# A change to a kernel

A Trainium2 kernel in Tile. Each change is traced through the code before it is run; then its result is given, and at the end why.

## The inputs

From the reference program:

~~~python
D_MODEL = 1024
BATCH = 1
SEQ = 128
DEPTH = 1
DEC_BATCH = 1
DEC_SEQ = 2048
PAST_LEN = 128
GRID_W = 64
W_BR = 512
N_BRANCH = 3
H_A = 4
DK = 128
DV = 128
CONV_K = 3
DELTA_CHUNK = 64
G_B = 4
CH_B = W_BR // G_B
CHUNK_B = 128
G_C = 4
CH_C = W_BR // G_C
N_IN = 3 * W_BR + 4 * H_A + 6 * W_BR + N_BRANCH * D_MODEL
EPS = 1e-6
kernel_name = 'hybrid_delta_sgu_fourier_flow_step'
_drawn_inputs = setup_inputs
def setup_inputs(seed: int = 0) -> dict:
    key = jax.random.key(seed)
    ks = jax.random.split(key, 24)
    nrm = lambda k, s: jax.random.normal(k, s, jnp.float32)
    dt = jnp.exp(jax.random.uniform(ks[8], (DEPTH, 2, H_A), jnp.float32) * (np.log(0.1) - np.log(0.001)) + np.log(0.001))
    return {
        'x_prompt': nrm(ks[0], (BATCH, SEQ, D_MODEL)),
        'x_sample': nrm(ks[1], (DEC_BATCH, DEC_SEQ, D_MODEL)),
        'state_delta': 0.5 * nrm(ks[2], (DEC_BATCH, DEPTH, 2, H_A, DK, DV)),
        'c': nrm(ks[3], (DEC_BATCH, D_MODEL)),
        'c_ctx': nrm(ks[4], (D_MODEL,)),
        'ln_g': 1.0 + 0.05 * nrm(ks[5], (DEPTH, D_MODEL)),
        'w_ada': 0.5 * D_MODEL ** -0.5 * nrm(ks[6], (DEPTH, D_MODEL, 3 * D_MODEL)),
        'b_ada': 0.02 * nrm(ks[7], (DEPTH, 3 * D_MODEL)),
        'w_in': D_MODEL ** -0.5 * nrm(ks[9], (DEPTH, D_MODEL, N_IN)),
        'conv_w': CONV_K ** -0.5 * nrm(ks[10], (DEPTH, CONV_K, 3 * W_BR)),
        'a_log': jnp.log(jax.random.uniform(ks[11], (DEPTH, 2, H_A), jnp.float32, 1.0, 16.0)),
        'dt_bias': dt + jnp.log(-jnp.expm1(-dt)),
        'o_norm_g': 1.0 + 0.05 * nrm(ks[12], (DEPTH, DV)),
        'sgu_norm_g': 1.0 + 0.05 * nrm(ks[13], (DEPTH, W_BR)),
        'w_spatial': CHUNK_B ** -0.5 * nrm(ks[14], (DEPTH, G_B, CHUNK_B, CHUNK_B)),
        'b_spatial': 1.0 + 0.02 * nrm(ks[15], (DEPTH, G_B, CHUNK_B)),
        'w_branch': W_BR ** -0.5 * nrm(ks[16], (DEPTH, N_BRANCH, W_BR, D_MODEL)),
        'w_out': D_MODEL ** -0.5 * nrm(ks[17], (DEPTH, D_MODEL, D_MODEL)),
        'final_g': 1.0 + 0.05 * nrm(ks[18], (D_MODEL,)),
    }
def setup_inputs(seed=0):
    import zlib
    import numpy as np
    out = dict(_drawn_inputs(seed))
    spreads = {}
    factors = {'state_delta': 4.312, 'o_norm_g': 8.0, 'sgu_norm_g': 8.0, 'b_spatial': 8.0}
    for name, (base, spread) in spreads.items():
        noise = np.random.default_rng([zlib.crc32(name.encode()), seed]).standard_normal(out[name].shape)
        drawn = base * np.exp(spread * noise) if base else spread * noise
        out[name] = __import__('jax').numpy.asarray(drawn.astype(out[name].dtype))
    for name, factor in factors.items():
        out[name] = (out[name] * factor).astype(out[name].dtype)
    return out
~~~

## The kernel

This version passes the check below. Parts that the changes do not touch are left out, as marked.

~~~python
import math
from contextlib import ExitStack
import numpy as np
import concourse.bass as bass
import concourse.tile as tile
from concourse import mybir
from concourse._compat import with_exitstack
F32 = mybir.dt.float32
F16 = mybir.dt.float16
I32 = mybir.dt.int32
BF16 = mybir.dt.bfloat16
AF = mybir.ActivationFunctionType
ALU = mybir.AluOpType
PSUM = bass.MemoryType.PSUM
DRAM = bass.MemoryType.DRAM
AX = mybir.AxisListType
P = 128
D = 1024
KT = 8
NS = 2048
NP = 128
NTOK = NS + NP
NCH = NTOK // P
H = 4
WB = 512
EPS = 1e-6
C_QKV, C_BD, C_ZA, C_U, C_V, C_ZB, C_XC, C_ZC, C_G = 0, 1536, 1552, 2064, 2576, 3088, 3600, 4112, 4624
QUOTA = 1.6
SCAN = 1.39
MT = 0.015
XB = 4
AD = (0, 2, 4, 6)
CQ = 545
FS = 4096.0
TBS = [(0, 512), (512, 512), (1024, 512), (1536, 512), (2048, 128)]
_CONSTS = [
# ... lines 37 to 41 left out
_COFF = {}
# ... lines 43 to 46 left out
_CW = _n
_CF = _COFF["dft2"][0]
# ... lines 49 to 69 left out
    for n_, (kind, k) in enumerate(planes):
# ... lines 71 to 84 left out
    def bd(ms):
        m = np.zeros((P, P))
        for n_, x in enumerate(ms):
            m[n_ * 32:(n_ + 1) * 32, n_ * 32:(n_ + 1) * 32] = x
        return m
# ... lines 90 to 98 left out
def hybrid_flow_kernel(ctx: ExitStack, tc: tile.TileContext, x_prompt, x_sample, state_delta, c, c_ctx, ln_g, w_ada,
# ... lines 100 to 102 left out
    V, A, G, PE, SY = nc.vector, nc.scalar, nc.gpsimd, nc.tensor, nc.sync
    uid, rot = [0], [0]
    def nm(s):
        uid[0] += 1
        return f"{s}_{uid[0]}"
    def pool(stack, name, bufs, **kw):
        return stack.enter_context(tc.tile_pool(name=name, bufs=bufs, **kw))
    def sb(pl, shape, tag, dt=F32, bufs=None):
        kw = {} if bufs is None else {"bufs": bufs}
        return pl.tile(list(shape), dt, tag=tag, name=nm(tag), **kw)
    cp = pool(ctx, "cp", 1)
    xnp = pool(ctx, "xnp", 1)
    wp = pool(ctx, "wp", 2)
    drp = pool(ctx, "drp", 1, space=DRAM)
    ps_mm = pool(ctx, "ps_mm", 3, space=PSUM)
    ps_d = [pool(ctx, f"ps_d{i}", 1, space=PSUM) for i in range(3)]
    ps_chain, ps_lev, ps_out = ps_d
    ps_x = pool(ctx, "ps_x", 2, space=PSUM)
    ep = pool(ctx, "ep", 2)
    def bank(pl, shape, tag="b"):
        if pl is ps_d:
            rot[0] += 1
            pl = ps_d[rot[0] % 3]
        return pl.tile(list(shape), F32, tag=tag, name=nm(tag))
    def dram(name, shape, dt=F32):
        return drp.tile(list(shape), dt, tag=name, name=name)
# ... lines 129 to 132 left out
    K = {n_: cst[:, a:b] for n_, (a, b) in _COFF.items() if b <= _CF}
# ... lines 134 to 138 left out
    def mm(out, l, r, start=True, stop=True):
        PE.matmul(out, l, r, start=start, stop=stop)
    def mm3(out, l, r):
        mm(out, l[0], r[0], True, False)
        mm(out, l[0], r[1], False, False)
        mm(out, l[1], r[0], False, True)
    def rsqrt(out, ss, mul, w):
        V.tensor_scalar(out, ss, mul, EPS, ALU.mult, ALU.add)
        G.tensor_tensor(out, out, mhalf.to_broadcast([P, w]), ALU.pow)
    def widened(ss, pl, tag):
        sb16 = sb(pl, [P, 1], tag + "b", BF16)
        V.tensor_copy(sb16, ss)
        return sb16
    def scales(ss, pl, tag, sb16=None):
        ps = bank(ps_x, [P, 1])
        mm(ps, ones16, widened(ss, pl, tag) if sb16 is None else sb16)
        t = sb(pl, [P, 4], tag)
        V.tensor_copy(t[:, 0:1], ps)
        h = t[:, 3:4].bitcast(I32)
        V.tensor_scalar(h, t[:, 0:1].bitcast(I32), 24, None, ALU.logical_shift_right)
        V.tensor_scalar(t[:, 1:2].bitcast(I32), h, -8388608.0, 204.0 * 8388608, ALU.mult, ALU.add)
        V.tensor_scalar(t[:, 2:3].bitcast(I32), h, 8388608.0, 50.0 * 8388608, ALU.mult, ALU.add)
        return t[:, 1:2], t[:, 2:3]
    def load_w(src, nkt, cols=P, hi=None, lo=None, tag="w", bufs=5):
        return convert(read_w(src, nkt, cols, tag), nkt, cols, hi, lo, tag, bufs)
    def read_w(src, nkt, cols=P, tag="w"):
        st = sb(wp, [P, nkt, cols], "wst" if cols == P else tag + "st", bufs=2 if cols == P else 1)
        SY.dma_start(st, src.rearrange("(k p) c -> p k c", p=P))
        return st
    def converting(w, st, nkt, cols=P, hi=None, lo=None, tag="w", bufs=5):
        wpool = bwp[0] if tag == "b" else wp
        if tag == "z":
# ... lines 171 to 174 left out
        w.hi = sb(wpool, [P, nkt, cols], tag + "hi", F16, bufs=bufs) if hi is None else hi
        w.lo = sb(wpool, [P, nkt, cols], tag + "lo", F16, bufs=bufs) if lo is None else lo
        ss = sb(wp, [P, 1], "wss", bufs=4)
        A.activation(w.lo, st, AF.Square, accum_out=ss)
# ... lines 179 to 187 left out
        w.inv = sb(wp, [P, 1], "winv", bufs=10)
        V.tensor_mul(w.inv, inv, isx)
        yield
        A.activation(w.hi, st, AF.Copy, scale=s)
        V.scalar_tensor_tensor(w.lo, st, s, w.hi, ALU.mult, ALU.subtract)
    def convert(st, nkt, *args, **kw):
        w = _W()
        for _ in converting(w, st, nkt, *args, **kw):
            pass
        return w
    xh = sb(xnp, [P, KT, NTOK], "xh", F16)
    xl = sb(xnp, [P, KT, NTOK], "xl", F16)
    def gemm_T(ps, w, c0, rh, rl, nkt=KT, start=True, stop=True):
        for k in range(nkt):
            mm(ps, w.hi[:, k, c0:c0 + P], rh[:, k, :], start and k == 0, False)
            mm(ps, w.hi[:, k, c0:c0 + P], rl[:, k, :], False, False)
            mm(ps, w.lo[:, k, c0:c0 + P], rh[:, k, :], False, stop and k == nkt - 1)
            if k % 2:
                pace.part(rh.shape[-1] / 400)
    def gemm_N(ps, lh, ll, w, c0, n, nkt=KT):
        for k in range(nkt):
            mm(ps, lh[:, k, :], w.hi[:, k, c0:c0 + n], k == 0, False)
            mm(ps, lh[:, k, :], w.lo[:, k, c0:c0 + n], False, False)
            mm(ps, ll[:, k, :], w.hi[:, k, c0:c0 + n], False, k == nkt - 1)
    w_in_, w_ada_, b_ada_ = w_in[0], w_ada[0], b_ada[0]
    xs_, xp_ = x_sample[0], x_prompt[0]
    def xrows(t0, n):
        return xs_[t0:t0 + n, :] if t0 < NS else xp_[t0 - NS:t0 - NS + n, :]
    wlist = []
# ... lines 217 to 222 left out
        for db in range(KT):
# ... lines 224 to 228 left out
    def read_next():
        if len(wread) < min(len(wdone) - len(wsteps) + 2, len(wlist)):
            src, nkt, tag, bufs = wlist[len(wread)]
            wread.append(read_w(src, nkt))
    def begin():
        i = len(wdone)
        if i >= goal[0] or (wlist[i][2] == "b" and not bwp):
            return False
        if len(wread) == i:
            read_next()
        wdone.append(_W())
        wsteps.append(converting(wdone[i], wread[i], wlist[i][1], tag=wlist[i][2], bufs=wlist[i][3]))
        return True
    def weight_step():
        if wlate[0] > 0:
            wlate[0] -= 1
            if wlate[0] == 0:
                read_next()
        if wsteps or begin():
            if next(wsteps[0], 1):
                wsteps.pop(0)
                wlate[0] = 2
    def fetch(upto):
        goal[0] = max(goal[0], min(upto, len(wlist)))
    def getw(n=1, ahead=0):
        i = wnext[0]
        wnext[0] += n
        fetch(i + n)
        while len(wdone) - len(wsteps) < i + n:
            weight_step()
        fetch(i + n + ahead)
        r = wdone[i:i + n]
        return r[0] if n == 1 else r
    def ahead(n):
        fetch(wnext[0] + n)
    class Pace:
        def __init__(self):
            self.gen, self.acc, self.quota, self.fine, self.given = None, 0.0, 1.0, False, 0.0
        def start(self, gen, quota):
            self.gen, self.acc, self.quota = gen, 0.0, quota
        def part(self, us):
            if self.fine:
                self.given += us
                self.steps(us)
        def tick(self, us):
            weight_step()
            self.steps(us - self.given)
            self.given = 0.0
        def steps(self, us):
            self.acc += us
            while self.gen is not None and self.acc >= self.quota:
                self.acc -= self.quota
                if next(self.gen, 0) == 0:
                    self.gen = None
        def drain(self):
            while self.gen is not None:
                if next(self.gen, 0) == 0:
                    self.gen = None
# ... lines 287 to 298 left out
    NPRM = 65
    prm = sb(p0p, [NPRM, P], "prm", bufs=1)
    pc = sb(cp, [P, NPRM], "pc")
    def columns():
        SY.dma_start(prm[0:8, :], ln_g.rearrange("o (k p) -> (o k) p", p=P))
        SY.dma_start(prm[8:44, :], conv_w[0].rearrange("t (k p) -> (t k) p", p=P))
        SY.dma_start(prm[44:48, :], sgu_norm_g.rearrange("o (k p) -> (o k) p", p=P))
        SY.dma_start(prm[48:49, :], o_norm_g)
        SY.dma_start(prm[49:65, :], b_ada[0, 0:2 * D].rearrange("(k p) -> k p", p=P))
        pp = bank(ps_x, [P, NPRM])
        PE.transpose(pp, prm, ident[:NPRM, :NPRM])
        V.tensor_copy(pc, pp)
# ... lines 311 to 317 left out
    def ada_sum(acc, st, ks, fresh=True):
        for g in range(2):
            for i, k in enumerate(ks):
                if i == 0 and fresh:
                    V.tensor_scalar(acc[:, g, :], st[:, i, :], scT[:, k, g:g + 1], None, ALU.mult)
                else:
                    V.scalar_tensor_tensor(acc[:, g, :], st[:, i, :], scT[:, k, g:g + 1], acc[:, g, :], ALU.mult, ALU.add)
    pa = bank(ps_x, [P, 16, 2])
    xts = {}
    def load_x(t0, tn):
        xt = sb(p0p, [P, tn // P, D], "xt")
        SY.dma_start(xt, xrows(t0, tn).rearrange("(j p) d -> p j d", p=P))
        xts[t0] = xt
# ... lines 331 to 334 left out
        ps = bank(ps_d, [2, 256])
# ... lines 336 to 362 left out
        sx, isx = scales(bss[:, 2:3], cp, "xsc")
# ... lines 364 to 380 left out
        jk = sb(p0p, [P, D], "jk", F16, bufs=1)
# ... lines 382 to 399 left out
            sg = sb(ep, [P, tn], "sg", bufs=4)
# ... lines 401 to 408 left out
    def h3(ap):
        return ap.rearrange("p (h x) -> p h x", h=H)
    LP = NTOK + 4
# ... lines 412 to 424 left out
    CN = _CW - _CF
    cf = sb(pool(cfs, "cfp", 1), [P, 2, CN], "cf", F16)
    def fourier_consts():
        for c0 in range(0, CN, WB):
            c1 = min(c0 + WB, CN)
            st = sb(ep, [P, c1 - c0], "st", bufs=3)
            SY.dma_start(st, consts[:, _CF + c0:_CF + c1])
            yield
            A.copy(cf[:, 0, c0:c1], st)
            V.tensor_tensor(cf[:, 1, c0:c1], st, cf[:, 0, c0:c1], ALU.subtract)
            yield
    v4s = ExitStack()
    v4p = pool(v4s, "v4p", 1)
    v4.extend(sb(v4p, [P, 4, KT, P], n_, F16) for n_ in ("v4hi", "v4lo"))
    a1 = ExitStack()
    a1p = pool(a1, "a1p", 2)
    def decays():
        pbs = sb(dq, [P, NCH, 16], "sq")
# ... lines 443 to 459 left out
        NH = 2 * NCH * H
# ... lines 461 to 474 left out
        A.activation(e0, e0, AF.Exp, scale=-1.0)
# ... lines 476 to 490 left out
        HN = NH // 2
# ... lines 492 to 507 left out
            gr = sb(a1p, [HN, P], "gr", bufs=1)
            V.tensor_copy(gr, pt)
            SY.dma_start(gamR[d], gr)
        negs = cst[:, _COFF["neg_f"][0]:_COFF["neg_b"][1]].rearrange("p (d o i) -> p d o i", d=2, o=1).to_broadcast([P, 2, H, P])
        def rows_of(t):
            if t % 5 in (0, 1):
                row = sb(dq, [P, 2, WB], "dc", bufs=2)
            elif t % 5 == 2:
                row = sb(dx, [P, 1024], "E").rearrange("p (d x) -> p d x", d=2)
            else:
                if t % 5 == 3:
                    xb[0] = sb(dx, [P, 2048], "XB")
                row = xb[0][:, (t % 5 - 3) * 1024:(t % 5 - 2) * 1024].rearrange("p (d x) -> p d x", d=2)
            row = row.rearrange("p d (h i) -> p d h i", h=H)
            for d in range(2):
                SY.dma_start(row[:, d], gamR[d, t * H:(t + 1) * H, :].rearrange("h (o i) -> o h i", o=1).to_broadcast([P, H, P]))
            return row
        def flush(t, row):
            A.activation(row, row, AF.Exp)
            A.dma_start(decD[t], row.rearrange("p d h i -> p d (h i)"))
# ... lines 528 to 573 left out
    wsn = sb(ep, [P, WB], "st", bufs=3).rearrange("p (g q) -> p g q", g=4)
# ... lines 575 to 585 left out
    GROUPS = [[16], list(range(0, 4)), list(range(4, 8)), list(range(8, 12)), list(range(12, 16))]
# ... lines 587 to 589 left out
    def chunk_off(t):
        return t * P if t < 16 else NS + 2
    def bc(col, n):
        return col.rearrange("p (h o) -> p h o", o=1).to_broadcast([P, H, n])
    d2 = pool(dl, "dqc", 1, side="right")
    def rows(part, t):
        x = sb(d2, [P, H, P], "kq" if part else "qr", bufs=3 if part else 2)
        SY.dma_start(x, qkvD[part * 4:part * 4 + 4, :, chunk_off(t):chunk_off(t) + P].rearrange("h p t -> p h t"))
        return x
    owed = []
    def late(dst, src):
        if owed:
            SY.dma_start(*owed.pop())
        if dst is not None:
            owed.append((dst, src))
    def prep(g, ci, t, nxt, held):
        tok = sb(dq, [P, 2, WB], "tok")
        ss = sb(dq, [P, 2, H], "ss2", bufs=2)
        cur = dict(held)
        def turned(part):
            ps = bank(ps_d, [P, WB])
            for h in range(H):
                PE.transpose(ps[:, hs(h)], cur[part][:, h, :], ident)
            return ps
        def norm(ps, i):
            sq = sb(dq, [P, WB], "sq")
            for h in range(H):
                A.activation(sq[:, hs(h)], ps[:, hs(h)], AF.Square, accum_out=ss[:, i, h:h + 1])
            V.tensor_scalar(ss[:, i, :], ss[:, i, :], EPS, None, ALU.add)
            G.tensor_tensor(ss[:, i, :], ss[:, i, :], mhalf.to_broadcast([P, H]), ALU.pow)
        def more(key, make):
            if nxt is not None:
                held[key] = make()
        more(1, lambda: rows(1, nxt))
        ps = turned(1)
# ... lines 625 to 638 left out
        T = sb(d2, [P, 2, WB], "T", F16)
        ps = bank(ps_d, [P, WB])
# ... lines 641 to 649 left out
        ps = bank(ps_d, [P, WB])
# ... lines 651 to 667 left out
        ps = bank(ps_d, [P, WB])
# ... lines 669 to 678 left out
    def decay_rows(t):
        dc = sb(dq, [P, 2, WB], "dc", bufs=2)
        SY.dma_start(dc, decD[t])
        return dc
    def base_inverse(g):
        nt = len(GROUPS[g])
        nb = 16 * nt
        XB = sb(dx, [P, 2048], "XB")
        X, tmp = XB[:, 0:1024], XB[:, 1024:2048]
        E = sb(dx, [P, 1024], "E")
# ... lines 689 to 694 left out
        for _ in range(8):
# ... lines 696 to 717 left out
    def zeroed(cols, tag):
        t = sb(dq, [P, cols], tag, F16)
        G.memset(t, 0.0)
        return t
    def level(d, t):
# ... lines 723 to 733 left out
        Rf, Tf, was = wide[k]
# ... lines 735 to 742 left out
        ES = Ef.rearrange("p (h b l w c) -> p h b l w c", h=H, b=4, l=2, w=2)
        wT, wR = 1 - d, d
        rows = lambda a, b: slice(64 * a + 32 * b, 64 * a + 32 * b + 32)
        first, second = slice(64 * a0, 64 * a0 + 64), slice(64 - 64 * a0, 128 - 64 * a0)
# ... lines 747 to 754 left out
        n_ = sb(dq, [P, 2, WB], "sn", F16, bufs=2)
        SY.dma_start(n_, nD[d][t])
        yield R16
        ps = bank(ps_l, [P, H, 2, 32])
# ... lines 759 to 761 left out
        src = ps[0:32].rearrange("p h a c -> p (h a c)")
# ... lines 763 to 770 left out
        ps = bank(ps_l, [P, 384])
# ... lines 772 to 778 left out
        yield R16
        def negated(hi, lo, src):
            A.activation(hi, src, AF.Copy, scale=-1.0 / FS)
            V.scalar_tensor_tensor(lo, src, -1.0 / FS, hi, ALU.mult, ALU.subtract)
# ... lines 783 to 786 left out
        ps = bank(ps_l, [P, H, 64])
        for h in range(H):
            mm3(ps[:, h], [n_[:, l, hs(h)] for l in range(2)], [T16[:, h, l].rearrange("p b c -> p (b c)") for l in range(2)])
        Q = q_hi[0]
# ... lines 791 to 794 left out
        A.activation(Qv[second, 0], ps[second], AF.Copy, scale=1.0 / FS)
        V.scalar_tensor_tensor(Qv[second, 1], ps[second], 1.0 / FS, Qv[second, 0], ALU.mult, ALU.subtract)
        yield R16
        ps = bank(ps_l, [P, H, 2, 32])
# ... lines 799 to 803 left out
    pair = lambda t_, h: (t_[:, 0, hs(h)], t_[:, 1, hs(h)])
    def split(t_, src, scale=1.0):
        A.activation(t_[:, 0, :], src, AF.Copy, scale=scale)
        V.scalar_tensor_tensor(t_[:, 1, :], src, scale, t_[:, 0, :], ALU.mult, ALU.subtract)
# ... lines 808 to 816 left out
        ps = bank(ps_out, [P, WB])
# ... lines 818 to 829 left out
    def scan():
        order = [(d, s_, t) for d in range(2) for s_, t in enumerate([16] + (list(range(16)) if d == 0 else list(range(15, -1, -1))))]
# ... lines 832 to 844 left out
        loaded = step_loads(0)
        lev = level(0, 16)
        R = next(lev)
        for _ in range(14):
# ... lines 849 to 857 left out
        for i_, (d, s_, t) in enumerate(order):
            if s_ == 0:
                S = S16 = None
# ... lines 861 to 913 left out
                    st = sb(dq, [P, WB], "of")
# ... lines 915 to 932 left out
        for _ in att:
            yield 1
    def finish(t, o):
        of = sb(dq, [P, WB], "of")
        SY.dma_start(of, ofD[t])
        G.tensor_tensor(o, o, of, ALU.add)
        ss = sb(dq, [P, H], "oss")
# ... lines 940 to 945 left out
        ps = bank(ps_out, [P, WB])
# ... lines 947 to 950 left out
        A.activation(of, o, AF.Square, accum_out=oss[0][:, t:t + 1])
# ... lines 952 to 974 left out
        held = {1: rows(1, 16), 2: rows(2, 16), 0: rows(0, 16), "dc": decay_rows(16)}
        yield from bounds()
        base = iter(())
        for i_, (g, ci, t) in enumerate(seq):
# ... lines 979 to 999 left out
        for _ in scan():
# ... lines 1001 to 1004 left out
    pace.start(delta(), QUOTA)
    def silu_unit(ti, w, by=None):
        t0, tn = TBS[ti]
        ps = bank(ps_mm, [P, tn])
        gemm_T(ps, w, 0, xh[:, :, t0:t0 + tn], xl[:, :, t0:t0 + tn])
        sg = sb(ep, [P, tn], "sg", bufs=4)
        with tc.high_priority():
            A.activation(sg, ps, AF.Sigmoid, scale=w.inv)
        with tc.high_priority():
            V.scalar_tensor_tensor(sg, ps, w.inv if by is None else by, sg, ALU.mult, ALU.mult)
        return sg
    def gate_unit(n, g, ti, w, src, sg=None, own=False):
        t0, tn = TBS[ti]
        if sg is None:
            own = True
            sg = silu_unit(ti, w)
        o = sb(ep, [P, tn], "st", bufs=3)
        G.tensor_tensor(o, sg, src, ALU.mult)
        A.activation(sg, o, AF.Square, accum_out=oss[n][:, g * 5 + ti:g * 5 + ti + 1])
        G.dma_start(obD[n][g, :, t0:t0 + tn], o)
        pace.tick(tn / 100 if own else 0.2)
# ... lines 1026 to 1032 left out
    ps = bank(ps_x, [P, 4, P])
# ... lines 1034 to 1039 left out
    def spatial(t, vn):
        vs = sb(bp, [P, 4, P], "vs", bufs=4)
        ps = bank(ps_x, [P, 4, P])
        for g in range(4):
            mm(ps[:, g, :], vn[:, g, :], wsT[:, g, :])
        for g in range(4):
            V.scalar_tensor_tensor(vs[:, g, :], ps[:, g, :], sgug(g), bsp[:, g, :], ALU.mult, ALU.add)
        vout.append((t, vs))
    def vstore():
        t, vs = vout.pop(0)
        SY.dma_start(vsD[:, :, t * P:(t + 1) * P].rearrange("g p t -> p g t"), vs)
    vout, vprev = [], None
    for t in range(NCH):
        ps = bank(ps_mm, [P, 4, P])
# ... lines 1054 to 1058 left out
        vn = sb(ep, [P, WB], "sg", bufs=4).rearrange("p (i c) -> p i c", i=4)
        with tc.high_priority():
            V.tensor_tensor(vn, ps, vinv.rearrange("p (i o) -> p i o", o=1).to_broadcast([P, 4, P]), ALU.mult)
        sq = sb(ep, [P, WB], "st", bufs=3)
        ss = sb(bp, [P, 1], "vss", bufs=3)
# ... lines 1064 to 1086 left out
        uw, zw = getw(2, 2)
# ... lines 1088 to 1102 left out
    for n_, (a, b) in _COFF.items():
# ... lines 1104 to 1110 left out
    XS, YS, PS_ = 2.0 ** -15, 2.0 ** -3, 2.0 ** -4
    for g in range(4):
        xw, zw = getw(2, 2)
        for gh in range(1):
# ... lines 1115 to 1151 left out
            def rows_in(q4):
                ps = bank(ps_x, [P, 4, P])
                for qq in range(4):
                    pl = q4 * 4 + qq
                    mm3(ps[:, qq, :], [Y1[:, l, pl * 4:pl * 4 + 4, :].rearrange("p a r -> p (a r)") for l in range(2)], K["dfth"])
                X2 = X2s[q4 % 2]
                for part, d_, s_ in ((0, slice(0, 65), slice(0, 65)), (1, slice(1, 64), slice(65, P))):
                    A.copy(X2[:, 0, :, part, d_], ps[:, :, s_])
                    V.tensor_tensor(X2[:, 1, :, part, d_], ps[:, :, s_], X2[:, 0, :, part, d_], ALU.subtract)
                V.tensor_copy(X2[:, :, :, 0, 127:64:-1], X2[:, :, :, 0, 1:64])
                V.tensor_scalar(X2[:, :, :, 1, 127:64:-1], X2[:, :, :, 1, 1:64], -1.0, None, ALU.mult)
                return X2
            def rows_out(q4, X2):
                pu = bank(ps_mm, [P, 4, P])
                for qq in range(4):
                    ca, cb = ("rc", "rms") if qq < 2 else (("rxa", "rxb") if (q4, qq) == (0, 2) else ("rms", "rmc"))
                    for i_, c_ in enumerate((ca, cb)):
                        x_, k_ = [X2[:, l, qq, i_, :] for l in range(2)], K[c_]
                        mm(pu[:, qq, :], x_[0], k_[0], i_ == 0, False)
                        mm(pu[:, qq, :], x_[0], k_[1], False, False)
                        mm(pu[:, qq, :], x_[1], k_[0], False, i_ == 1)
                us = sb(fp, [P, 8, 32], "us", bufs=2)
                A.copy(us.rearrange("p k r -> p (k r)"), pu[:, 2:4].rearrange("p a r -> p (a r)"))
                uc = pu[:, 0:2].rearrange("p a (k r) -> p (a k) r", r=32)
                k0, k1 = max(1, 8 * q4), 8 * q4 + 8
                n0 = k0 - 8 * q4
                V.tensor_tensor(yv[:, k0:k1, :], uc[:, n0:8, :], us[:, n0:8, :], ALU.add)
                V.tensor_tensor(yv[:, 64 - k0:64 - k1:-1, :], uc[:, n0:8, :], us[:, n0:8, :], ALU.subtract)
                if n0:
                    A.copy(yv[:, 0, :], uc[:, 0, :])
                    A.copy(yv[:, 32, :], us[:, 0, :])
            yp = columns_of(*prev)
            fronts, held = [], None
            for q4 in range(5):
                if q4 < 3:
                    fronts.append(silu_unit(q4, zw, zc))
                    pace.tick(4.0)
                nx = rows_in(q4) if q4 < 4 else None
                if held is not None:
                    rows_out(q4 - 1, held)
                    pace.tick(2.5)
                held = nx
                if q4 == 2:
                    ps = bank(ps_x, [P, P])
                    for i_, kc in enumerate(([k_[:, 0:P] for k_ in K["dftcs"]], K["dftms"])):
                        y_ = [yp[:, l, i_ * P:(i_ + 1) * P] for l in range(2)]
                        mm(ps, kc[0], y_[0], i_ == 0, False)
                        mm(ps, kc[0], y_[1], False, False)
                        mm(ps, kc[1], y_[0], False, i_ == 1)
                    A.activation(yT[:, NS:NTOK], ps, AF.Copy, scale=YS / PS_)
            for ti, (t0, tn) in enumerate(TBS):
                gate_unit(2, g, ti, zw, yT[:, t0:t0 + tn], fronts[ti] if ti < 3 else silu_unit(ti, zw, zc), ti > 2)
    fs.close()
    cfs.close()
    dxs.close()
    mD = dram("mrg", [KT, P, NTOK])
    HALVES = [(0, 1024, TBS[0:2]), (1024, 1152, TBS[2:])]
    ms_ = ExitStack()
    bwp.append(pool(ms_, "bwp", 1))
    big = pool(ms_, "big", 1)
    o16 = sb(big, [P, 2, 4, NTOK], "big", F16)
    def branch_scale(n, cols):
        ss = sb(ep, [P, 1], "bss2")
        V.tensor_reduce(ss, oss[n][:, 0:cols], AX.X, ALU.add)
        return scales(ss, ep, "bsc")
    def branch_block(n, s, t0, tn):
        for g in range(4):
            st = sb(ep, [P, tn], "st", bufs=3)
            SY.dma_start(st, obD[n][g, :, t0:t0 + tn])
            yield
            A.activation(o16[:, 0, g, t0:t0 + tn], st, AF.Copy, scale=s)
            V.scalar_tensor_tensor(o16[:, 1, g, t0:t0 + tn], st, s, o16[:, 0, g, t0:t0 + tn], ALU.mult, ALU.subtract)
    def merge(n, first, inv, each=None, halves=HALVES, mid=None, then=None):
        steps, sinv = iter(()), None
        for db in range(KT):
            gw, bw = getw(2, 2)
            binv = sb(ep, [P, 2], "binv")
            V.tensor_mul(binv[:, 0:1], inv, bw.inv)
            V.tensor_mul(binv[:, 1:2], binv[:, 0:1], sx)
            if each is not None:
                each(db)
            if db == KT - 1 and then is not None:
                s_, sinv = branch_scale(*then)
            for h0, hn, tbs in halves:
                mrow = sb(big, [P, hn], "mrow", bufs=2)
                if not first:
                    SY.dma_start(mrow, mD[db][:, h0:h0 + hn])
                if each is not None and (n == 0 or db > 3):
                    next(gates, 0)
                for t0, tn in tbs:
                    if first and db == 0:
                        for tb in TBS[0:2] if t0 == 0 else TBS[TBS.index((t0, tn)) + 1:][:1]:
                            for _ in branch_block(n, s1_, *tb):
                                pass
                    ps = bank(ps_mm, [P, tn])
                    gemm_T(ps, gw, 0, xh[:, :, t0:t0 + tn], xl[:, :, t0:t0 + tn])
                    sg = sb(ep, [P, tn], "sg", bufs=4)
                    with tc.high_priority():
                        A.activation(sg, ps, AF.Sigmoid, scale=gw.inv)
                    ps = bank(ps_mm, [P, tn])
                    gemm_T(ps, bw, 0, o16[:, 0, :, t0:t0 + tn], o16[:, 1, :, t0:t0 + tn], nkt=4)
                    mr = mrow[:, t0 - h0:t0 - h0 + tn]
                    if first:
                        with tc.high_priority():
                            V.scalar_tensor_tensor(mr, ps, binv[:, 1:2], sg, ALU.mult, ALU.mult)
                    else:
                        with tc.high_priority():
                            V.scalar_tensor_tensor(sg, ps, binv[:, 1:2], sg, ALU.mult, ALU.mult)
                        G.tensor_tensor(mr, mr, sg, ALU.add)
                    pace.tick(tn * MT)
                    if sinv is not None:
                        for _ in steps:
                            pass
                        steps = branch_block(then[0], s_, t0, tn)
                        next(steps, 0)
                (SY if first else G).dma_start(mD[db][:, h0:h0 + hn], mrow)
                if mid is not None and db == KT - 1:
                    mid(h0)
        for _ in steps:
            pass
        return sinv
    gateD = dram("gate", [2, D])
    def gate_rows():
        for blk in range(4):
            cs = slice(2 * D + blk * 256, 2 * D + (blk + 1) * 256)
            acc = sb(ep, [P, 512], "sg", bufs=4).rearrange("p (g c) -> p g c", g=2)
            for k0 in range(0, KT, 4):
                st = sb(wp, [P, 4, 256], "wst", bufs=2)
                SY.dma_start(st, w_ada_[k0 * P:(k0 + 4) * P, cs].rearrange("(k p) c -> p k c", p=P))
                yield 1
                ada_sum(acc, st, range(k0, k0 + 4), k0 == 0)
                yield 1
            gr = sb(ep, [P, 512], "st", bufs=3)[0:2, 0:256]
            SY.dma_start(gr, b_ada_[None, cs].to_broadcast([2, 256]))
            ps = bank(ps_x, [2, 256])
            for g in range(2):
                mm(ps, sel[:, g, :], acc[:, g, :], g == 0, g == 1)
            V.tensor_add(gr, ps, gr)
            SY.dma_start(gateD[:, blk * 256:(blk + 1) * 256], gr)
    gates = gate_rows()
    s1_, inv_ = branch_scale(1, 20)
    inv_ = merge(1, True, inv_, then=(2, 20))
    def finish_delta(db):
        if db == KT - 1:
            pace.drain()
    inv_ = merge(2, False, inv_, finish_delta, then=(0, 17))
    cs_.close()
    orp = pool(ctx, "orp", 1, side="right")
    whi = sb(orp, [P, KT, D], "wohi", F16)
    wlo = sb(orp, [P, KT, D], "wolo", F16)
    winv = sb(orp, [P, KT], "winv8")
    def out_w(i):
        w = load_w(w_out[0][:, i * P:(i + 1) * P], KT, hi=whi[:, :, i * P:(i + 1) * P], lo=wlo[:, :, i * P:(i + 1) * P])
        V.tensor_mul(winv[:, i:i + 1], w.inv, sx)
    def out_prep(t, pl, tag, hl=None):
        mt = sb(pl, [P, KT, P], tag, bufs=2)
        SY.dma_start(mt, mD[:, :, t * P:(t + 1) * P].rearrange("k p t -> p k t"))
        if hl is None:
            mh = sb(orp, [P, KT, P], "mh", F16, bufs=3)
            ml = sb(orp, [P, KT, P], "ml", F16, bufs=3)
        else:
            mh = sb(wp, [P, KT, P], "whi", F16, bufs=4)
            ml = sb(wp, [P, KT, P], "wlo", F16, bufs=4)
        ss = sb(orp, [P, 1], "mss", bufs=2)
        with tc.high_priority():
            A.activation(ml, mt, AF.Square, accum_out=ss)
            s, inv = scales(ss, orp, "msc")
            A.activation(mh, mt, AF.Copy, scale=s)
            V.scalar_tensor_tensor(ml, mt, s, mh, ALU.mult, ALU.subtract)
        inv8 = sb(orp, [P, KT], "inv8", bufs=6)
        V.tensor_scalar(inv8, winv, inv, None, ALU.mult)
        return mh, ml, inv8
    pre, gp = [], []
    def half_gate(i):
        t = sb(ep, [P, 512], "st", bufs=3)
        SY.dma_start(t, gateD[1:2, i * 512:(i + 1) * 512].to_broadcast([P, 512]))
        gp.append(t)
    def ahead_out(h0):
        if h0:
            for i, t in enumerate(order[:5]):
                pre.append(out_prep(t, *((wp, "wst") if i % 3 else (big, "mrow")), None if i < 3 else wp))
            for i in range(2):
                half_gate(i)
                scale_gate(gp[i], gp[i], pre[0][2][:, 4 * i:4 * i + 4])
    def scale_gate(out, src, inv):
        k = inv.shape[-1]
        G.tensor_tensor(out.rearrange("p (k x) -> p k x", k=k), src.rearrange("p (k x) -> p k x", k=k),
                        inv.rearrange("p (k o) -> p k o", o=1).to_broadcast([P, k, P]), ALU.mult)
    order = [16] + list(range(8, 16)) + list(range(8))
    def tail(db):
        out_w(db)
        if db == KT - 1:
            for _ in gates:
                pass
    merge(0, False, inv_, tail, HALVES[::-1], ahead_out)
    ms_.close()
    wo = _W()
    wo.hi, wo.lo = whi, wlo
    op = pool(ctx, "op", 2)
    gb = sb(op, [P, D], "gb", bufs=1)
    SY.dma_start(gb, gateD[0:1, :].to_broadcast([P, D]))
    fg = sb(op, [P, D], "fg", bufs=1)
    SY.dma_start(fg, final_g[None, :].to_broadcast([P, D]))
    part = sb(op, [P, 2], "part", bufs=1)
    for i_, t in enumerate(order):
        mh, ml, inv8 = pre[i_]
        xr = sb(op, [P, D], "xr")
        SY.dma_start(xr, xrows(t * P, P))
        hh = sb(op, [P, D], "hh")
        if i_:
            gt = sb(op, [P, D], "gt")
            scale_gate(gt, gb, inv8)
        for i in range(2):
            cs = slice(i * 512, (i + 1) * 512)
            ps = bank(ps_mm, [P, 512])
            gemm_N(ps, mh, ml, wo, i * 512, 512)
            dst, gc = (hh[:, cs], gt[:, cs]) if i_ else (gp[i], gp[i])
            with tc.high_priority():
                V.tensor_tensor(dst, ps, gc, ALU.mult)
            (V if i_ == 16 else G).tensor_tensor(hh[:, cs], dst, xr[:, cs], ALU.add)
            if i_ == 16:
                A.activation(xr[:, cs], hh[:, cs], AF.Square, accum_out=part[:, i:i + 1])
        if i_ < 12:
            pre.append(out_prep(order[i_ + 5], op, "mt"))
        ss2 = sb(op, [P, 1], "hss")
        if i_ == 16:
            G.tensor_tensor(ss2, part[:, 0:1], part[:, 1:2], ALU.add)
        else:
            A.activation(xr, hh, AF.Square, accum_out=ss2)
        rsqrt(ss2, ss2, 1.0 / D, 1)
        for cs in ([slice(0, 512), slice(512, D)] if i_ == 16 else [slice(0, D)]):
            V.scalar_tensor_tensor(hh[:, cs], hh[:, cs], ss2, fg[:, cs], ALU.mult, ALU.mult)
            SY.dma_start(y_sample[0, t * P:(t + 1) * P, cs] if t < 16 else y_prompt[0, :, cs], hh[:, cs])
_INS = ['x_prompt', 'x_sample', 'state_delta', 'c', 'c_ctx', 'ln_g', 'w_ada', 'b_ada', 'w_in', 'conv_w', 'a_log',
        'dt_bias', 'o_norm_g', 'sgu_norm_g', 'w_spatial', 'b_spatial', 'w_branch', 'w_out', 'final_g']
_OUTS = [((1, NP, D), 'float32'), ((1, NS, D), 'float32'), ((1, 1, 2, H, P, P), 'float32')]
def kernel(**inputs):
    import numpy as _np
    import concourse.bacc as _bacc
    import concourse.tile as _tile
    from concourse import mybir as _mybir
    from concourse.bass_utils import run_bass_kernel_spmd as _run
    nc = _bacc.Bacc("TRN2", target_bir_lowering=False, num_devices=1)
    arrays, args = {}, []
    for name in _INS + ["consts"]:
        a = _const_array() if name == "consts" else _np.ascontiguousarray(inputs[name])
        arrays[f"in_{name}_dram"] = a
        args.append(nc.dram_tensor(f"in_{name}_dram", a.shape, _mybir.dt.from_np(a.dtype), kind="ExternalInput").ap())
    for i, (shape, dtype) in enumerate(_OUTS):
        dt = _mybir.dt.from_np(_np.dtype(dtype))
        args.append(nc.dram_tensor(f"out_{i}_dram", shape, dt, kind="ExternalOutput").ap())
    with _tile.TileContext(nc, schedule_with_timeline_sim=True) as tc:
        hybrid_flow_kernel(tc, *args)
    r = _run(nc, [arrays], core_ids=[0])
    return tuple(r.results[0][f"out_{i}_dram"] for i in range(len(_OUTS)))
~~~

## The check

Each version is built for the chip and then run in the instruction-level simulator with its race detector on. The run must end, and the outputs must be finite and agree with the reference within bounds. A version can fail by a data race, a semaphore race, a deadlock, NaN or inf, wrong values, a read of memory that it has not written, or a refusal by the build. The simulator fills memory that was never written with NaN and refuses most reads of bytes that still belong to an earlier tile. Tile gives a tile its slot at its first write; tiles of one tag take their slots in the order in which the code first writes them, while other ready work may be reordered; a deadlock over slots is found when the kernel is built. The race detector takes semaphore waits and drains, with what follows from them, as order. Queue order serves between TensorE's matmuls and transposes, except in the row-tile case below; on another engine it does not order a compute instruction's write after an earlier compute instruction's read, whatever the distance. It also counts as data races, when nothing orders them, two engines on one PSUM bank and 32-partition quadrant, reads included; two matmuls from different row tiles of one tiling mode into one bank and quadrant; and two Pool instructions in which different Q7 cores both read or both write the same 16 partitions, the cores being counted from each operand's start partition. A wait on an engine's compute instruction covers its earlier compute instructions. Most reads of SBUF or PSUM bytes last written under another tensor's name are refused, padding included.

## Change 1, to the kernel above

~~~diff
--- before.py
+++ after.py
@@ -1221,7 +1221,7 @@
             yield
             A.activation(o16[:, 0, g, t0:t0 + tn], st, AF.Copy, scale=s)
             V.scalar_tensor_tensor(o16[:, 1, g, t0:t0 + tn], st, s, o16[:, 0, g, t0:t0 + tn], ALU.mult, ALU.subtract)
-    def merge(n, first, inv, each=None, halves=HALVES, mid=None, then=None):
+    def merge(n, first, inv, each=None, halves=HALVES, mid=None, then=None, work=iter(())):
         steps, sinv = iter(()), None
         for db in range(KT):
             gw, bw = getw(2, 2)
@@ -1236,7 +1236,7 @@
                 mrow = sb(big, [P, hn], "mrow", bufs=2)
                 if not first:
                     SY.dma_start(mrow, mD[db][:, h0:h0 + hn])
-                if each is not None and (n == 0 or db > 3):
+                if each is not None and n and db > 3:
                     next(gates, 0)
                 for t0, tn in tbs:
                     if first and db == 0:
@@ -1259,6 +1259,7 @@
                             V.scalar_tensor_tensor(sg, ps, binv[:, 1:2], sg, ALU.mult, ALU.mult)
                         G.tensor_tensor(mr, mr, sg, ALU.add)
                     pace.tick(tn * MT)
+                    next(work, 0)
                     if sinv is not None:
                         for _ in steps:
                             pass
@@ -1297,91 +1298,248 @@
     inv_ = merge(2, False, inv_, finish_delta, then=(0, 17))
     cs_.close()
     orp = pool(ctx, "orp", 1, side="right")
-    whi = sb(orp, [P, KT, D], "wohi", F16)
-    wlo = sb(orp, [P, KT, D], "wolo", F16)
-    winv = sb(orp, [P, KT], "winv8")
-    def out_w(i):
-        w = load_w(w_out[0][:, i * P:(i + 1) * P], KT, hi=whi[:, :, i * P:(i + 1) * P], lo=wlo[:, :, i * P:(i + 1) * P])
-        V.tensor_mul(winv[:, i:i + 1], w.inv, sx)
-    def out_prep(t, pl, tag, hl=None):
-        mt = sb(pl, [P, KT, P], tag, bufs=2)
+    gq = sb(orp, [P, 4, 4, 2, 4, P], "gq", F16)
+    wos = sb(orp, [P, KT + 1], "wos")
+    uinv = sb(orp, [P, KT], "uinv")
+    twD = dram("tw", [P, 3, 4, 1024], F16)
+    uD = dram("uw", [KT, P, 2, 1024], F16)
+    wsc, gatec = [], []
+    kept = tc.keep_in_program_order
+    def half16():
+        return sb(orp, [P, KT, P], "t16", F16, bufs=2)
+    def block(i):
+        st = sb(orp, [P, KT, P], "ost", bufs=3)
+        SY.dma_start(st, w_out[0][:, i * P:(i + 1) * P].rearrange("(k p) c -> p k c", p=P))
+        gr = sb(orp, [P, P], "ogr", bufs=3)
+        SY.dma_start(gr, gateD[0:1, i * P:(i + 1) * P].to_broadcast([P, P]))
+        return i, st, gr.rearrange("p (o c) -> p o c", o=1).to_broadcast([P, KT, P])
+    def squared(i, st, gr):
+        ss = sb(orp, [P, 1], "uss", bufs=2)
+        kept(A.activation(half16(), st, AF.Square, accum_out=ss))
+        us_, inv = scales(ss, orp, "usc2")
+        V.tensor_copy(uinv[:, i:i + 1], inv)
+        us1 = sb(orp, [P, 1], "us1", bufs=2)
+        V.tensor_copy(us1, us_)
+        return i, st, gr, us1
+    def ungated(i, st, gr, us_):
+        hi, lo = half16(), half16()
+        kept(A.activation(hi, st, AF.Copy, scale=us_))
+        kept(V.scalar_tensor_tensor(lo, st, us_, hi, ALU.mult, ALU.subtract))
+        for l, t in enumerate((hi, lo)):
+            SY.dma_start(uD[i][:, l], t.rearrange("p k c -> p (k c)"))
+        kept(V.tensor_tensor(st, st, gr, ALU.mult))
+        kept(A.activation(half16(), st, AF.Square, accum_out=wos[:, i:i + 1]))
+    def paired(hi, lo, src):
+        kept(A.copy(hi, src))
+        kept(V.tensor_tensor(lo, src, hi, ALU.subtract))
+    def stored(n, j, src):
+        t = sb(orp, [P, 2, 4, P], "t16", F16, bufs=2)
+        paired(t[:, 0], t[:, 1], src)
+        SY.dma_start(twD[:, n, j], t.rearrange("p l k c -> p (l k c)"))
+    def quarters(i, st, gr):
+        j = i % 4
+        kept(V.scalar_tensor_tensor(st, st, wsc[0], gr, ALU.mult, ALU.mult))
+        if i < 4:
+            paired(gq[:, 0:2, j, 0], gq[:, 0:2, j, 1], st.rearrange("p (n k) c -> p n k c", n=2))
+            yield
+            return
+        x_, y_ = st[:, 0:4], st[:, 4:8]
+        sub = lambda out, a, b: kept(V.tensor_tensor(out, a, b, ALU.subtract))
+        paired(gq[:, 2, j, 0], gq[:, 2, j, 1], y_)
+        t = sb(ep, [P, 4, P], "st", bufs=3)
+        sub(t, y_, x_)
+        stored(1, j, t)
+        yield
+        sub(x_, x_, gq[:, 0, j, 0])
+        sub(x_, x_, gq[:, 0, j, 1])
+        stored(0, j, x_)
+        sub(y_, y_, x_)
+        yield
+        paired(gq[:, 3, j, 0], gq[:, 3, j, 1], y_)
+        sub(x_, gq[:, 1, j, 0], y_)
+        kept(V.tensor_tensor(x_, x_, gq[:, 1, j, 1], ALU.add))
+        stored(2, j, x_)
+        yield
+    def out_weights():
+        for _ in gates:
+            yield
+        read, sq = None, None
+        for i in range(KT + 2):
+            was, sq = sq, squared(*read) if read is not None else None
+            read = block(i) if i < KT else None
+            if was is not None:
+                ungated(*was)
+            yield
+        order_ = [0, 4, 1, 5, 2, 6, 3, 7]
+        nxt = block(order_[0])
+        V.tensor_reduce(wos[:, KT:KT + 1], wos[:, 0:KT], AX.X, ALU.add)
+        wsc.extend(scales(wos[:, KT:KT + 1], orp, "osc"))
+        yield
+        for i in order_[1:] + [None]:
+            now, nxt = nxt, block(i) if i is not None else None
+            yield from quarters(*now)
+        for i in range(2):
+            gatec.append(sb(ep, [P, 512], "st", bufs=3))
+            SY.dma_start(gatec[i], gateD[1:2, i * 512:(i + 1) * 512].to_broadcast([P, 512]))
+    def m_load(t, pl, tag):
+        mt = sb(pl, [P, KT, P], tag, bufs=4 if tag == "mt" else 2)
         SY.dma_start(mt, mD[:, :, t * P:(t + 1) * P].rearrange("k p t -> p k t"))
-        if hl is None:
-            mh = sb(orp, [P, KT, P], "mh", F16, bufs=3)
-            ml = sb(orp, [P, KT, P], "ml", F16, bufs=3)
-        else:
-            mh = sb(wp, [P, KT, P], "whi", F16, bufs=4)
-            ml = sb(wp, [P, KT, P], "wlo", F16, bufs=4)
-        ss = sb(orp, [P, 1], "mss", bufs=2)
-        with tc.high_priority():
-            A.activation(ml, mt, AF.Square, accum_out=ss)
-            s, inv = scales(ss, orp, "msc")
-            A.activation(mh, mt, AF.Copy, scale=s)
-            V.scalar_tensor_tensor(ml, mt, s, mh, ALU.mult, ALU.subtract)
-        inv8 = sb(orp, [P, KT], "inv8", bufs=6)
-        V.tensor_scalar(inv8, winv, inv, None, ALU.mult)
-        return mh, ml, inv8
-    pre, gp = [], []
-    def half_gate(i):
-        t = sb(ep, [P, 512], "st", bufs=3)
-        SY.dma_start(t, gateD[1:2, i * 512:(i + 1) * 512].to_broadcast([P, 512]))
-        gp.append(t)
+        return mt
+    def m_scale(mts, by=None):
+        jk = half16()
+        ss = sb(orp, [P, 3], "mss", bufs=2)
+        for i, mt in enumerate(mts):
+            A.activation(jk, mt, AF.Square, accum_out=ss[:, i:i + 1])
+        if len(mts) > 1:
+            V.tensor_add(ss[:, 2:3], ss[:, 0:1], ss[:, 1:2])
+        s, inv = scales(ss[:, 2:3] if len(mts) > 1 else ss[:, 0:1], orp, "msc")
+        minv = sb(orp, [P, 1], "minv", bufs=3)
+        V.tensor_copy(minv, inv) if by is None else V.tensor_mul(minv, inv, by)
+        return s, minv
+    def halved(hi, lo, src, s):
+        A.activation(hi, src, AF.Copy, scale=s)
+        V.scalar_tensor_tensor(lo, src, s, hi, ALU.mult, ALU.subtract)
+    def pair_sums(a, b):
+        s, minv = m_scale([a, b], wsc[1])
+        yield
+        sf = [sb(orp, [P, 2, 4, P], "ost", bufs=3) for _ in range(2)]
+        a11, a12, a21, a22 = a[:, 0:4], a[:, 4:8], b[:, 0:4], b[:, 4:8]
+        G.tensor_tensor(sf[0][:, 0], a21, a22, ALU.add)
+        G.tensor_tensor(sf[0][:, 1], sf[0][:, 0], a11, ALU.subtract)
+        G.tensor_tensor(sf[1][:, 0], a11, a21, ALU.subtract)
+        G.tensor_tensor(sf[1][:, 1], a12, sf[0][:, 1], ALU.subtract)
+        summed.append((a, b, sf, s, minv))
+    def pair_operands(i, a, b, sf, s, minv):
+        v = xl.rearrange("p k t -> p (k t)")[:, (i % 2) * 7168:(i % 2 + 1) * 7168].rearrange("p (l s k c) -> p l s k c", l=2, s=7, k=4)
+        operands.append((v, minv))
+        halved(v[:, 0, 0:2].rearrange("p s k c -> p (s k) c"), v[:, 1, 0:2].rearrange("p s k c -> p (s k) c"), a, s)
+        yield
+        for h in range(2):
+            halved(v[:, 0, 3 + 2 * h:5 + 2 * h], v[:, 1, 3 + 2 * h:5 + 2 * h], sf[h], s)
+            yield
+        halved(v[:, 0, 2], v[:, 1, 2], b[:, 4:8], s)
+        yield
+    def run(gen):
+        for _ in gen:
+            pass
+    summed, operands = [], []
+    PAIRS = [(t, t + 1) for t in list(range(8, 16, 2)) + list(range(0, 8, 2))]
     def ahead_out(h0):
         if h0:
-            for i, t in enumerate(order[:5]):
-                pre.append(out_prep(t, *((wp, "wst") if i % 3 else (big, "mrow")), None if i < 3 else wp))
-            for i in range(2):
-                half_gate(i)
-                scale_gate(gp[i], gp[i], pre[0][2][:, 4 * i:4 * i + 4])
-    def scale_gate(out, src, inv):
-        k = inv.shape[-1]
-        G.tensor_tensor(out.rearrange("p (k x) -> p k x", k=k), src.rearrange("p (k x) -> p k x", k=k),
-                        inv.rearrange("p (k o) -> p k o", o=1).to_broadcast([P, k, P]), ALU.mult)
-    order = [16] + list(range(8, 16)) + list(range(8))
-    def tail(db):
-        out_w(db)
-        if db == KT - 1:
-            for _ in gates:
-                pass
-    merge(0, False, inv_, tail, HALVES[::-1], ahead_out)
+            run(pair_sums(*[m_load(t, wp, "wst") for t in PAIRS[0]]))
+    work = out_weights()
+    merge(0, False, inv_, None, HALVES[::-1], ahead_out, work=work)
     ms_.close()
-    wo = _W()
-    wo.hi, wo.lo = whi, wlo
+    with tc.high_priority():
+        run(pair_operands(0, *summed[0]))
+    tw = xh.rearrange("p k t -> p (k t)")[:, 0:12288].rearrange("p (n j l k c) -> p n j l k c", n=3, j=4, l=2, k=4)
+    for n in range(3):
+        SY.dma_start(tw[:, n].rearrange("p j l k c -> p j (l k c)"), twD[:, n])
     op = pool(ctx, "op", 2)
-    gb = sb(op, [P, D], "gb", bufs=1)
-    SY.dma_start(gb, gateD[0:1, :].to_broadcast([P, D]))
+    loaded = [m_load(t, op, "mt") for t in PAIRS[1]]
+    def rows_of(t):
+        hh = sb(op, [P, D], "hh", bufs=5)
+        SY.dma_start(hh, xrows(t * P, P))
+        return hh
     fg = sb(op, [P, D], "fg", bufs=1)
-    SY.dma_start(fg, final_g[None, :].to_broadcast([P, D]))
-    part = sb(op, [P, 2], "part", bufs=1)
-    for i_, t in enumerate(order):
-        mh, ml, inv8 = pre[i_]
-        xr = sb(op, [P, D], "xr")
-        SY.dma_start(xr, xrows(t * P, P))
-        hh = sb(op, [P, D], "hh")
-        if i_:
-            gt = sb(op, [P, D], "gt")
-            scale_gate(gt, gb, inv8)
-        for i in range(2):
-            cs = slice(i * 512, (i + 1) * 512)
-            ps = bank(ps_mm, [P, 512])
-            gemm_N(ps, mh, ml, wo, i * 512, 512)
-            dst, gc = (hh[:, cs], gt[:, cs]) if i_ else (gp[i], gp[i])
-            with tc.high_priority():
-                V.tensor_tensor(dst, ps, gc, ALU.mult)
-            (V if i_ == 16 else G).tensor_tensor(hh[:, cs], dst, xr[:, cs], ALU.add)
-            if i_ == 16:
-                A.activation(xr[:, cs], hh[:, cs], AF.Square, accum_out=part[:, i:i + 1])
-        if i_ < 12:
-            pre.append(out_prep(order[i_ + 5], op, "mt"))
+    jk = sb(op, [P, D], "ojk", F16, bufs=1)
+    def final(hh, t, sq=None):
         ss2 = sb(op, [P, 1], "hss")
-        if i_ == 16:
-            G.tensor_tensor(ss2, part[:, 0:1], part[:, 1:2], ALU.add)
+        if sq is None:
+            A.activation(jk, hh, AF.Square, accum_out=ss2)
         else:
-            A.activation(xr, hh, AF.Square, accum_out=ss2)
+            G.tensor_tensor(ss2, sq[:, 0:1], sq[:, 1:2], ALU.add)
         rsqrt(ss2, ss2, 1.0 / D, 1)
-        for cs in ([slice(0, 512), slice(512, D)] if i_ == 16 else [slice(0, D)]):
+        for cs in ([slice(0, D)] if sq is None else [slice(0, 512), slice(512, D)]):
             V.scalar_tensor_tensor(hh[:, cs], hh[:, cs], ss2, fg[:, cs], ALU.mult, ALU.mult)
             SY.dma_start(y_sample[0, t * P:(t + 1) * P, cs] if t < 16 else y_prompt[0, :, cs], hh[:, cs])
+    L, R = slice(0, 512), slice(512, D)
+    for i_, (ta, tb) in enumerate(PAIRS):
+        v, minv = operands[i_]
+        ha, hb = rows_of(ta), rows_of(tb)
+        if i_ == 0:
+            SY.dma_start(fg, final_g[None, :].to_broadcast([P, D]))
+        def coming():
+            if i_ == 0:
+                yield from pair_sums(*loaded)
+            nx = [m_load(t, op, "mt") for t in PAIRS[i_ + 2]] if i_ + 2 < len(PAIRS) else None
+            if i_ + 1 < len(PAIRS):
+                yield from pair_operands(i_ + 1, *summed[i_ + 1])
+            if nx is not None:
+                yield from pair_sums(*nx)
+        ahead_ = coming()
+        def formed(slot, w):
+            rot[0] += 1
+            ps = bank(ps_mm if rot[0] % 2 else ps_d, [P, 512])
+            for k in range(4):
+                mm(ps, v[:, 0, slot, k, :], w[:, :, 0, k, :], k == 0, False)
+                mm(ps, v[:, 0, slot, k, :], w[:, :, 1, k, :], False, False)
+                mm(ps, v[:, 1, slot, k, :], w[:, :, 0, k, :], False, k == 3)
+            next(ahead_, 0)
+            return ps
+        def held(ps):
+            t = sb(ep, [P, 512], "sg", bufs=4)
+            with tc.high_priority():
+                A.activation(t, ps, AF.Copy, scale=minv)
+            return t
+        def joined(dst, ps, other):
+            with tc.high_priority():
+                V.scalar_tensor_tensor(dst, ps, minv, other, ALU.mult, ALU.add)
+            return dst
+        def added(dst, src):
+            G.tensor_tensor(dst, dst, src, ALU.add)
+        temp = lambda: sb(ep, [P, 512], "sg", bufs=4)
+        u1 = held(formed(0, gq[:, 0]))
+        added(ha[:, L], u1)
+        u2 = joined(temp(), formed(4, gq[:, 3]), u1)
+        added(ha[:, R], u2)
+        joined(ha[:, L], formed(1, gq[:, 1]), ha[:, L])
+        u5 = held(formed(3, tw[:, 0]))
+        added(ha[:, R], u5)
+        u3 = joined(temp(), formed(5, tw[:, 1]), u2)
+        added(hb[:, L], u3)
+        joined(ha[:, R], formed(6, gq[:, 2]), ha[:, R])
+        final(ha, ta)
+        added(u5, u3)
+        added(hb[:, R], u5)
+        joined(hb[:, L], formed(2, tw[:, 2]), hb[:, L])
+        final(hb, tb)
+        run(ahead_)
+        if i_ == len(PAIRS) - 3:
+            mt = m_load(16, op, "mt")
+            s, minv = m_scale([mt])
+            mh, ml = half16(), half16()
+            halved(mh, ml, mt, s)
+            inv8 = sb(orp, [P, KT], "inv8")
+            V.tensor_scalar(inv8, uinv, minv, None, ALU.mult)
+            for i in range(2):
+                g3 = lambda t_: t_.rearrange("p (k x) -> p k x", k=4)
+                G.tensor_tensor(g3(gatec[i]), g3(gatec[i]), inv8[:, 4 * i:4 * i + 4].rearrange("p (k o) -> p k o", o=1).to_broadcast([P, 4, P]), ALU.mult)
+            h16 = rows_of(16)
+            ublocks = []
+        if i_ >= len(PAIRS) - 2:
+            for i in range(4):
+                if i_ == len(PAIRS) - 2:
+                    ub = [sb(wp, [P, KT, P], n_, F16, bufs=4) for n_ in ("whi", "wlo")]
+                    for l in range(2):
+                        SY.dma_start(ub[l].rearrange("p k c -> p (k c)"), uD[i][:, l])
+                else:
+                    t = sb(op, [P, 2, KT, P], "mt", F16, bufs=4)
+                    SY.dma_start(t.rearrange("p l k c -> p l (k c)"), uD[4 + i])
+                    ub = [t[:, l] for l in range(2)]
+                ublocks.append(ub)
+    part = sb(op, [P, 2], "part", bufs=1)
+    for i, cs in enumerate((L, R)):
+        ps = bank(ps_mm, [P, 4, P])
+        for b_ in range(4):
+            wb = _W()
+            wb.hi, wb.lo = ublocks[4 * i + b_]
+            gemm_N(ps[:, b_], mh, ml, wb, 0, P)
+        with tc.high_priority():
+            V.tensor_tensor(gatec[i], ps.rearrange("p b c -> p (b c)"), gatec[i], ALU.mult)
+        V.tensor_tensor(h16[:, cs], gatec[i], h16[:, cs], ALU.add)
+        A.activation(jk[:, cs], h16[:, cs], AF.Square, accum_out=part[:, i:i + 1])
+    final(h16, 16, part)
 _INS = ['x_prompt', 'x_sample', 'state_delta', 'c', 'c_ctx', 'ln_g', 'w_ada', 'b_ada', 'w_in', 'conv_w', 'a_log',
         'dt_bias', 'o_norm_g', 'sgu_norm_g', 'w_spatial', 'b_spatial', 'w_branch', 'w_out', 'final_g']
 _OUTS = [((1, NP, D), 'float32'), ((1, NS, D), 'float32'), ((1, 1, 2, H, P, P), 'float32')]
~~~

### Trace

1. Hunks in order.
- `merge` gains the parameter `work`; the `gates` step now needs `n` nonzero; `next(work, 0)` is added once per token block.
- `orp`: `whi`, `wlo`, `winv` go. New are `gq` [P,4,4,2,4,P] F16, `wos`, `uinv`, DRAM `twD` and `uD`, tags "t16" (bufs 2), "ost" (3), "ogr" (3), "uss", "us1".
- `block`, `squared`, `ungated`, `paired`, `stored`, `quarters`, `out_weights`: seven weight combinations for a Strassen-Winograd product, and `gatec` from ep "st" (3 slots).
- `m_load`, `m_scale`, `pair_sums`, `pair_operands`: operands written into `xl`; `tw` is a view of `xh`.
- `merge(0, ..., None, HALVES[::-1], ahead_out, work=work)`; `tail` is removed.
- Final loop over 8 pairs: banks of `ps_mm` and `ps_d`, ep "sg", op "mt" (4), "hh" (5); chunk 16 goes through `uD`.

2. Does `work` finish? No `run(work)` follows `merge`. The merge calls `next(work, 0)` 8 db × 5 blocks = 40 times. Yields left in `gates`: it has 4 blk × 2 × 2 = 16 yields; merge 2 steps it for db 4 to 7 in 2 halves, 8 calls; 8 yields remain. The `range(KT + 2)` loop yields 10, the scale step 1, `quarters` 4 × 1 + 4 × 3 = 16. The total is 35. Call 36 runs the `gatec` loads and ends the generator, and 36 ≤ 40. Call 36 is db 7 (35 calls precede it), first half, first block `TBS[2]`, before `mid(1024)`. So `wsc[1]` exists when `ahead_out` calls `pair_sums`, and `gatec` has two entries.

3. Is `gateD` complete before `block(0)`? `for _ in gates` exhausts the generator, including the last store, before the first `block`. Both accesses go to a pool DRAM tile, which Tile tracks.

4. ep "st" with two `gatec` tiles held from db 7 to the end: one slot of three stays free. Merge 0 has `then=None`, so `branch_block` is not started in it, and `first` is false. The final loop uses "sg", not "st". `finish` (partly left out) was drained in merge 2. The `t` of `quarters` is released by `stored(1, j, t)` before `gatec` is written. No later allocation waits on a held slot.

5. "ost", 3 slots. Trip i of the first loop: `squared(i-1)`, `block(i)`, `ungated(i-2)`. Live are blocks i-2, i-1, i, three tiles. `block(i)` takes the slot of block i-3, whose last reader was traced in trip i-1. The second loop holds `now` and `nxt`. In `pair_sums` each call takes 2: `summed[0]` holds two, `pair_operands(0)` reads them after `ms_.close()`, before `pair_sums(*loaded)` is traced. Later, `coming` traces `pair_operands(i_+1)` before `pair_sums(nx)`. Each new `sf` waits only on readers traced earlier.

6. "t16", 2 slots. `ungated`: `hi`, `lo`, both stored by DMA, then a third tile waits for the store of `hi`; that store depends on nothing later. At `i_ == 5`: `mh, ml = half16(), half16()` hold both slots until the last matmuls. Does a later `half16()` come? `coming` for `i_ = 5` runs `pair_sums(PAIRS[7])` inside the `formed` calls, before `mh`. For `i_ = 6` and 7, `nx` is None, and `pair_operands` takes no "t16". The `jk` of `m_scale([mt])` is written before `mh`; `ml` reuses its slot after one Square. No cycle forms.

7. op "mt", 4 slots of 4096 bytes (the F16 [P,2,KT,P] form is also 4096). `loaded` takes 2; `i_ = 0` loads pair 2, making 4. `i_ = 1` loads pair 3 into the slots of pair 1, last read by `pair_operands(1)` in `i_ = 0`. At `i_ = 5`, pair 7 is live (2), pair 6 is released by `pair_operands(6)`, chunk 16 takes a third. At `i_ = 7` four `t` tiles need all four slots: pair 7 was read in `i_ = 6`, chunk 16 in `i_ = 5`. All are free.

8. "hh", 5 slots: `h16` is held from `i_ = 5`, two pairs share the other four. "minv", 3 slots: m0 and m1 are made by `i_ = 0`, m2 later in it; m(i+2) needs the slot of m(i-1), done. At `i_ = 5`: m7 takes the slot of m4, m16 that of m5, whose readers are all traced. Does the rebinding `s, minv = m_scale([mt])` corrupt `held` and `joined`? The next trip starts with `v, minv = operands[i_]`, which restores it. `operands[i_+1]` is appended within trip `i_`, at the latest by `run(ahead_)`. The "msc" scale `s` has one slot: its readers `pair_operands(i+1)` are traced before the next `m_scale`; for `i_ = 5`, `s` of pair 7 is read in `i_ = 6`.

9. That last case needs following. `scales` allocates `t = sb(pl, [P, 4], tag)` in `orp`, a pool of `bufs` 1, tag "msc", one slot. Trip `i_ = 5`: `pair_sums(PAIRS[7])` makes tile A, and `summed[7]` keeps `s = A[:, 1:2]`. Then `m_scale([mt])` makes tile B under the same tag. B's first write, `V.tensor_copy(t[:, 0:1], ps)`, needs the slot, so it waits for the release of A. The last readers of A are `halved(..., s)` in `pair_operands(7)`, traced in `i_ = 6`. Tile may reorder ready work, so the question is whether those readers depend on B.

10. `pair_operands(7)` writes half 1 of `xl`, after the matmuls of pair 5 read it; it reads "mt" of pair 7 and `sf` of pair 7. None depends on B, nor on a new tile. So it can be scheduled ahead of B. What waits on B: `mh`, `ml`, m16, `inv8`, `gatec`, one `ps_x` bank of two, and the release of chunk 16's "mt" slot, so also the `t` tiles of `i_ = 7`. No `ps_x` user follows. `h16` is a DMA. "sg", "hss" and the banks of pair 6 do not follow B. The widened tile "mscb" is read by the matmul only. No cycle over slots exists; B is merely delayed.

11. Algebra. B11 = gq0, B21 = gq1 (blocks 0 to 3, row halves), x = B12, y = B22 = gq2. tw1 = B22−B12 = T3; tw0 = B12−B11 = T1; gq3 = B22−T1 = T2; tw2 = B21−T2 = −T4. Slots: 0 a11, 1 a12, 2 a22, 3 S1 = a21+a22, 4 S2 = S1−a11, 5 S3 = a11−a21, 6 S4 = a12−S2. C11 = P1 + a12·B21. u2 = P1 + S2·T2. C12 = u2 + S1·T1 + S4·B22. C21 = u3 + a22·(−T4), u3 = u2 + S3·T3. C22 = u3 + u5. These are the Winograd identities. Order 0,4,1,5 writes `gq[:, 0:2, j]` before block j+4 reads it. `ungated` multiplies a copy only for `wos`; blocks are reloaded.

12. Range and scale. `scales` gives s = 2^(77−h−127+127−...) matched with its inverse (exponents 204−h and 50+h sum to 254); s is about 2^14 over the norm of the whole tile, and single elements lie far below the norm, so sums of four stay inside F16. The old factor: `w.inv = inv·isx`, times `sx`, cancels to `inv`, which `uinv` and `wsc[1]` hold. `mrow` carries `binv[:, 1:2] = inv·bw.inv·sx`, as before.

13. Views and operands. `xl` has 17408 elements, 14336 used; `xh` 12288 used, written under the same tensor names after the merge's reads. "sg": u1, u2, u5, u3 fill 4 slots. The moving operand `w[:, :, 0, k, :]` is 4×128 = 512 columns, one bank. GpSimd touches SBUF only, all operands from partition 0. In chunk 16 each `gemm_N` group ends before the next start clears the bank's bits; the Trainium skill, "PSUM — Partial Sum Buffer", says data stays.

14. Space. `orp` before: 32 + 12 KiB. After: `gq` 32, "t16" 4, "ost" 12, "ogr" 1.5, about 49.5 KiB. `op` before: 4+4+8+8+8+8 = 40 KiB; after 16+20+4+2 = 42 KiB. Growth is about 7.5 KiB; the other pools are partly left out, so the total cannot be formed.

15. Weighing. No certain fault was found. The riskiest place is the single "msc" slot at `i_ = 5`, closed because `pair_operands(7)` depends on nothing that follows B; it relies on reordering that `kept` does not touch there. Space is the next risk. The forecast is a pass.

Verdict before the run: it passes the check (chance of passing: 60 in 100).

### Result

The version passed the check.

## Why change 1 passed

A near version deadlocked:

~~~text
DeadlockException: Deadlock detected!
Tile ost_2931_23963 (needed by I-23964, InstDMACopy from kernel.py::1312) is waiting for a slot of tag 'ost' of pool 'orp' (bufs=3); all of that tag's slots are held by ost_2883_23739, ost_2898_23811, ost_2913_23882.
Tile ogr_2932_23965 (needed by I-23966, InstDMACopy from kernel.py::1314) is waiting for a slot of tag 'ogr' of pool 'orp' (bufs=3); all of that tag's slots are held by ogr_2884_23741, ogr_2899_23813, ogr_2914_23884.
Tile usc2_2912_23876 (needed by I-23877, InstTensorCopy from kernel.py::156) is waiting for a slot of tag 'usc2' of pool 'orp' (bufs=1); all of that tag's slots are held by usc2_2897_23805.
[cut]
~~~

From that version to this one:

~~~diff
--- before.py
+++ after.py
@@ -1319,5 +1319,7 @@
         us_, inv = scales(ss, orp, "usc2")
         V.tensor_copy(uinv[:, i:i + 1], inv)
-        return i, st, gr, us_
+        us1 = sb(orp, [P, 1], "us1", bufs=2)
+        V.tensor_copy(us1, us_)
+        return i, st, gr, us1
     def ungated(i, st, gr, us_):
         hi, lo = half16(), half16()
~~~

The change could most easily have broken on the one-slot scale tiles. `scales` allocates `t = sb(pl, [P, 4], tag)` in `orp`, a pool of `bufs` 1, so "usc2" has a single slot. By the check, a tile gets its slot at its first write, and the slot is freed only after the previous tile's readers have run.

In `out_weights`, trip i traces `squared` for block i-1 before `ungated` for block i-2. In the near version `squared` returned `us_`, a view of the "usc2" tile. The next "usc2" tile therefore needed the slot while `ungated` still had to read the old one. The message shows this: usc2_2912_23876 waits for the slot that usc2_2897_23805 holds, and "ost" and "ogr" stall behind it.

The message is cut before the link that closes the cycle. Likely that link runs through the `kept` instructions around those readers.

`V.tensor_copy(us1, us_)` breaks the hold. Both copies out of the "usc2" tile are traced in `squared`, so it is released there. "us1" has 2 slots for the two live scales.

The "msc" tile also outlives a later `m_scale([mt])`. It likely holds because `pair_operands` writes into `xl`, takes no tile and uses no `kept`. No chip run is shown.

The trace in hindsight. Steps 9 and 10 tested the right hazard, a one-slot `scales` tile read after its successor is traced, and closed it for "msc". The trace never tested "usc2". It named "us1" only in step 1, so the line that the near version shows to be needed went unexamined.



Step 2's count of 8 + 10 + 1 + 16 = 35 yields against 40 calls recounts correctly. Step 14 rested on left-out pools, and step 4 rested on the left-out parts of `finish`. The pass settles the space doubt and the reordering at `i_ = 5` for the build and the simulator.

To carry over. When a change software-pipelines a helper whose result is a view of a one-slot tile, such as the output of `scales`, check every such tag for readers traced after the next allocation. For each, check whether those readers can still run first, given slot order and `keep_in_program_order`, or whether the value is copied to a tag with enough slots.
